# A change to a kernel

A Trainium2 kernel in Tile. Each change is traced through the code before it is run; then its result is given, and at the end why.

## The inputs

From the reference program:

~~~python
D_MODEL = 1024
BATCH = 1
SEQ = 256
DEPTH = 1
CHUNK = 64
CONV_CH = D_MODEL
CONV_K = 31
D_INNER = 2 * D_MODEL
HEAD_DIM = 64
N_HEADS = D_INNER // HEAD_DIM
N_GROUPS = 8
HEADS_PER_GROUP = N_HEADS // N_GROUPS
D_STATE = 128
SSM_CONV_K = 4
XBC_CH = D_INNER + 2 * N_GROUPS * D_STATE
FFN_HIDDEN = ((8 * D_MODEL // 3 + 255) // 256) * 256
RMS_EPS = 1e-6
LN_EPS = 1e-5
OFF_Z = 2 * CONV_CH
OFF_XBC = OFF_Z + D_INNER
OFF_DT = OFF_XBC + XBC_CH
OFF_GATE = OFF_DT + N_HEADS
IN_COLS = OFF_GATE + 2 * D_MODEL
LRU_HEADS = 16
LRU_HEAD_DIM = 64
D_LRU = LRU_HEADS * LRU_HEAD_DIM
SC_GROUPS = 8
SC_GROUP_DIM = 64
D_SC = SC_GROUPS * SC_GROUP_DIM
D_MIX = D_LRU + D_SC
D_IN = 2 * D_LRU + 3 * D_SC
LRU_CONV_WIDTH = 4
SC_CONV_WIDTH = 3
RG_C = 8.0
D_FF = 3 * D_MODEL
FFN_CONV_WIDTH = 3
EPS = 1e-6
_drawn_inputs = setup_inputs
def setup_inputs(seed=0):
    out = dict(first_inputs(seed))
    for name, value in second_inputs(seed + 1).items():
        if name != "x":
            out[name + "_2"] = value
    return out
def setup_inputs(seed=0):
    import zlib
    import numpy as np
    out = dict(_drawn_inputs(seed))
    spreads = {}
    factors = {'gate_b': 8.0,
     'glu_b': 4.783,
     'conv_ln_b': 5.726,
     'conv_pw_b': 3.452,
     'ssm_conv_b': 2.689,
     'norm1_g_2': 5.926,
     'lru_conv_b_2': 27.568,
     'lru_ba_2': 64.0,
     'lru_bx_2': 64.0,
     'norm2_g_2': 46.376,
     'final_g_2': 7.493}
    for name, (base, spread) in spreads.items():
        noise = np.random.default_rng([zlib.crc32(name.encode()), seed]).standard_normal(out[name].shape)
        drawn = base * np.exp(spread * noise) if base else spread * noise
        out[name] = jnp.asarray(drawn.astype(out[name].dtype))
    for name, factor in factors.items():
        out[name] = (out[name] * factor).astype(out[name].dtype)
    return out
~~~

## The kernel

This version passes the check below.

~~~python
from collections import deque
from contextlib import ExitStack, contextmanager
from functools import partial
import concourse.bass as bass
import concourse.tile as tile
from concourse import mybir
from concourse._compat import with_exitstack
F32 = mybir.dt.float32
F32R = mybir.dt.float32r
BF16 = mybir.dt.bfloat16
AF = mybir.ActivationFunctionType
ALU = mybir.AluOpType
PSUM = bass.MemoryType.PSUM
P = 128
T = 256
DM = 1024
FH = 2816
DFF = 3072
RMS_EPS = 1e-6
LN_EPS = 1e-5
OFF_Z, OFF_XBC, OFF_DT, OFF_GATE = 2048, 4096, 8192, 8224
AHEAD = 1
WARM = 8
DTLATE = 15.0
WHOLE = (0, 14, 38, 40)
ROUNDS = 1
VERBOSE = 0
MIX = 1.0
PIECE = 4
THIN = (56, 57, 58, 90, 91, 92, 110, 111, 112)
REST = 3.0
FINE = 1
UBUFS = 30
NPROD = (4, 4, 4, 4)
LATER = 200.0
RATE = 1.5
DELAY = 2
XLATE = 0.0
SOON = 20.0
TOL = 100.0
TABLE_US = 8.0
COLS = [
    ("mix_pre_g", 8), ("glu_b", 16), ("conv_dw_w", 31 * 8), ("conv_dw_b", 8),
    ("conv_ln_g", 8), ("conv_ln_b", 8), ("conv_pw_b", 8), ("ssm_conv_w", 4 * 32),
    ("ssm_conv_b", 32), ("gate_b", 16), ("d_skip", 16), ("ssm_norm_g", 16),
    ("dt_bias", 1), ("a_log", 1),
    ("lru_conv_w_2", 4 * 8), ("lru_conv_b_2", 8), ("lru_ba_2", 8), ("lru_bx_2", 8),
    ("lru_lambda_2", 8), ("sc_conv_w_2", 3 * 4), ("ffn_conv_w_2", 3 * 48),
]
COFF, _n = {}, 0
for _name, _w in COLS:
    COFF[_name] = _n
    _n += _w
NCOL = _n
K8 = [(0, 4), (4, 4)]
K12 = [(8, 4), (0, 4), (4, 4)]
K22 = [(0, 2)] + [(k, 4) for k in range(2, 22, 4)]
K24 = [(k, 4) for k in range(0, 24, 4)]
K_ID, K_LOW, K_MASK, K_E, K_SEL, K_N = 0, 128, 256, 384, 416, 432
def free_size(ap):
    n = 1
    for d in ap.shape[1:]:
        n *= d
    return n
def cost_ns(eng, method, args, kw):
    out = args[0]
    n = free_size(out)
    if eng == "pe":
        if method == "transpose":
            return 0.8333 * n
        lhs = args[1]
        if lhs.dtype == BF16:
            return 0.4167 * n
        if lhs.dtype == F32R:
            return (0.4167 if n >= 256 else 1.6667) * n
        return (1.6667 if free_size(lhs) > 64 else 0.9) * n
    if eng == "act":
        t = (51 if args[1].space == PSUM else 93) + 0.8333 * n
        t += 93 * sum(isinstance(kw.get(k), bass.AP) for k in ("bias", "scale"))
        return t + (92 if "accum_out" in kw else 0)
    if eng == "dve":
        if method == "scalar_tensor_tensor":
            return (129 if isinstance(args[2], bass.AP) else 67) + 1.042 * n
        if method == "tensor_scalar":
            return (129 if isinstance(args[2], bass.AP) else 67) + 0.52 * n
        if method in ("tensor_copy", "memset"):
            return 67 + 0.52 * n
        return 67 + (6.3 if method == "reciprocal" else 1.042) * n
    return 100 + 0.9 * n
class Op:
    __slots__ = ("i", "eng", "ns", "calls", "prio", "deps", "tiles", "func", "dma")
class Recorder:
    LATENCY = 130.0
    TABLES = {AF.Exp: 1, AF.Sigmoid: 2, AF.Silu: 3, AF.Gelu_apprx_tanh: 4, AF.Sqrt: 5}
    def __init__(self, nc):
        self.nc, self.ops, self.clock, self.offset, self.group = nc, [], 0.0, 0.0, None
        self.seen, self.open = {}, False
        self.tensors = {}
    def engine(self, key, eng):
        return Engine(self, key, eng)
    @contextmanager
    def shift(self, us):
        old, self.offset = self.offset, self.offset + us
        yield
        self.offset = old
    @contextmanager
    def block(self):
        self.open, self.group = True, None
        yield
        self.open, self.group = False, None
    def region(self, ap):
        t = ap.tensor
        row = 1
        for d in t.shape[1:]:
            row *= d
        if ap.space == PSUM:
            return (0, 128, 0, row)
        p, f = divmod(ap.offset, row)
        last = f + sum((n - 1) * s for s, n in ap.ap[1:])
        return (p, p + ap.ap[0][1], f, last + 1)
    def add(self, key, eng, method, args, kw):
        outs = [args[0]] + ([kw["accum_out"]] if "accum_out" in kw else [])
        ins = [x for x in (*args[1:], *(v for k, v in kw.items() if k != "accum_out")) if isinstance(x, bass.AP)]
        dma = method == "dma_start"
        ns = 60.0 if dma else cost_ns(key, method, args, kw)
        if self.open and self.group is not None:
            op = self.group
            op.ns += ns
        else:
            op = Op()
            op.i, op.eng, op.ns, op.calls, op.deps, op.tiles = len(self.ops), key, ns, [], set(), set()
            op.prio = self.clock + self.offset
            op.func = args[2] if key == "act" and not dma else None
            op.dma = 0
            self.ops.append(op)
            self.group = op
        if dma:
            op.dma = 4 * free_size(args[0]) * args[0].shape[0]
        op.calls.append((eng, method, args, kw))
        if key == "pe":
            self.clock += ns / 1000
        for aps, w in ((ins, False), (outs, True)):
            for ap in aps:
                t = ap.tensor
                if not hasattr(t, "tag_meta"):
                    continue
                self.tensors[t.name] = t
                op.tiles.add(t.name)
                r = self.region(ap)
                kept = []
                for o, q, ow in self.seen.setdefault(t.name, []):
                    hit = q[0] < r[1] and r[0] < q[1] and q[2] < r[3] and r[2] < q[3]
                    if hit and (w or ow) and o != op.i:
                        op.deps.add(o)
                    inside = r[0] <= q[0] and q[1] <= r[1] and r[2] <= q[2] and q[3] <= r[3]
                    if not (w and inside):
                        kept.append((o, q, ow))
                if (op.i, r, w) not in kept:
                    kept.append((op.i, r, w))
                self.seen[t.name] = kept
    def links(self):
        ops = self.ops
        self.succ = [[] for _ in ops]
        for o in ops:
            for d in o.deps:
                self.succ[d].append(o.i)
        self.uses, self.order, self.where = {}, {}, {}
        for o in ops:
            for t in sorted(o.tiles):
                if t not in self.uses:
                    self.where[t] = self.tensors[t].tag
                    self.order.setdefault(self.where[t], []).append(t)
                self.uses[t] = self.uses.get(t, 0) + 1
    def place(self, prio):
        ops, succ, where = self.ops, self.succ, self.where
        n = len(ops)
        users, order = dict(self.uses), {k: list(v) for k, v in self.order.items()}
        slots = {}
        for t, tag in where.items():
            slots.setdefault(tag, [(0.0, k, ()) for k in range(self.tensors[t].tag_meta.bufs)])
        wait = [len(o.deps) for o in ops]
        ready, end, start = [0.0] * n, [0.0] * n, [0.0] * n
        self.after = [[] for _ in ops]
        placed, mine_of, touched, number = set(), {}, {}, 1000
        free, able = {}, {}
        for o in ops:
            able.setdefault(o.eng, set())
            free[o.eng] = 0.0
            if not wait[o.i]:
                able[o.eng].add(o.i)
        table, dma_free = 0, 0.0
        out = []
        def slot_time(new):
            s = 0.0
            for tag in {where[t] for t in new}:
                mine = [t for t in new if where[t] == tag]
                earlier = min(order[tag].index(t) for t in mine)
                if len(slots[tag]) < earlier + len(mine):
                    return None
                s = max(s, sorted(slots[tag])[len(mine) - 1][0])
            return s
        while len(out) < n:
            best = None
            for e, ids in able.items():
                cand = []
                low = None
                for i in ids:
                    s = max(free[e], ready[i])
                    if best is not None and s > best[0] + TOL:
                        continue
                    if low is not None and s > low + TOL:
                        continue
                    new = [t for t in ops[i].tiles if t not in placed]
                    if new:
                        q = slot_time(new)
                        if q is None:
                            continue
                        s = max(s, q)
                    if low is None or s < low:
                        low = s
                    cand.append((s, i))
                pick = None
                for s, i in cand:
                    if s <= low + TOL:
                        p = prio[i]
                        if e == "act" and self.TABLES.get(ops[i].func, table) != table:
                            p += TABLE_US
                        if pick is None or (p, i) < pick[:2]:
                            pick = (p, i, s)
                if pick and (best is None or pick[2] < best[0]):
                    best = (pick[2], pick[1], e)
            if best is None:
                raise RuntimeError("no instruction can be placed")
            s, i, e = best
            o = ops[i]
            ns = o.ns
            if e == "act":
                f = self.TABLES.get(o.func)
                if f is not None and f != table:
                    table, ns = f, ns + 1283
                elif o.func == AF.Tanh and table in (0, 5):
                    table, ns = 1, ns + 1283
            start[i], free[e] = s, s + ns
            end[i] = s + ns
            if o.dma:
                dma_free = max(dma_free, s + 1500) + o.dma / 360
                end[i] = dma_free + 500
            able[e].discard(i)
            for t in o.tiles - placed:
                placed.add(t)
                tag = where[t]
                k = min(slots[tag])
                slots[tag].remove(k)
                order[tag].remove(t)
                for j in k[2]:
                    self.after[j].append(i)
            for t in o.tiles:
                users[t] -= 1
                touched.setdefault(t, []).append(i)
                if not users[t]:
                    number += 1
                    slots[where[t]].append((max(end[j] for j in touched[t]) + 50, number, tuple(touched[t])))
            for j in succ[i]:
                lat = 0.0 if ops[j].eng == e == "pe" else self.LATENCY
                ready[j] = max(ready[j], end[i] + lat)
                wait[j] -= 1
                if not wait[j]:
                    able[ops[j].eng].add(j)
            out.append(o)
        self.span, self.start, self.end_of = max(end), start, end
        return out
    def latest(self):
        ops, late, cursor = self.ops, {}, {}
        for o in sorted(ops, key=lambda o: (-self.end_of[o.i], -o.i)):
            t = cursor.get(o.eng, self.span)
            for j in self.succ[o.i]:
                t = min(t, late[j] - (0.0 if ops[j].eng == o.eng == "pe" else self.LATENCY))
            for j in self.after[o.i]:
                if j in late:
                    t = min(t, late[j] - 50)
            hold = self.end_of[o.i] - self.start[o.i]
            late[o.i] = t - hold
            cursor[o.eng] = t - (60.0 if o.dma else hold)
        return [late[o.i] / 1000 for o in ops]
    def schedule(self):
        self.links()
        prio = [o.prio for o in self.ops]
        best, out = None, None
        for k in range(ROUNDS):
            got = self.place(prio)
            if VERBOSE: print(k, self.span)
            if best is None or self.span < best:
                best, out, keep = self.span, got, (self.start, self.end_of)
            late = self.latest()
            prio = [MIX * l + (1 - MIX) * p for l, p in zip(late, prio)]
        self.span, (self.start, self.end_of) = best, keep
        return out
    def issue(self, call):
        eng, method, args, kw = call
        return getattr(eng, method)(*args, **kw)
    def run(self, tc):
        with tc.manual_schedule():
            for o in self.schedule():
                for call in o.calls:
                    self.issue(call)
class Engine:
    def __init__(self, rec, key, eng):
        self.rec, self.key, self.eng = rec, key, eng
    def __getattr__(self, method):
        return partial(self.put, method)
    def put(self, method, *args, **kw):
        self.rec.add(self.key, self.eng, method, args, kw)
@with_exitstack
def block_kernel(ctx: ExitStack, tc: tile.TileContext, a: dict, out: bass.AP):
    nc = tc.nc
    rec = Recorder(nc)
    act, dve, pe = rec.engine("act", nc.scalar), rec.engine("dve", nc.vector), rec.engine("pe", nc.tensor)
    sync, pool = rec.engine("sp", nc.sync), rec.engine("pool", nc.gpsimd)
    cp = ctx.enter_context(tc.tile_pool(name="cp", bufs=1))
    wp = ctx.enter_context(tc.tile_pool(name="wp", bufs=3))
    hp = ctx.enter_context(tc.tile_pool(name="hp", bufs=4))
    bp = ctx.enter_context(tc.tile_pool(name="bp", bufs=7))
    tp = ctx.enter_context(tc.tile_pool(name="tp", bufs=9))
    sp = ctx.enter_context(tc.tile_pool(name="sp", bufs=16))
    cvp = ctx.enter_context(tc.tile_pool(name="cvp", bufs=4))
    prp = ctx.enter_context(tc.tile_pool(name="prp", bufs=2))
    up = ctx.enter_context(tc.tile_pool(name="up", bufs=UBUFS))
    pa = ctx.enter_context(tc.tile_pool(name="pa", bufs=4, space=PSUM))
    pm = ctx.enter_context(tc.tile_pool(name="pm", bufs=4, space=PSUM))
    cnt = [0]
    def nm(s):
        cnt[0] += 1
        return f"{s}{cnt[0]}"
    def u(dt=F32, shape=(P, 2, T)):
        return up.tile(list(shape), dt, tag="u", name=nm("u"))
    def big(dt=F32, shape=(P, DM)):
        return bp.tile(list(shape), dt, tag="b", name=nm("b"))
    def row(dt=F32, shape=(64, T)):
        return tp.tile(list(shape), dt, tag="t", name=nm("t"))
    def small(n):
        return sp.tile([P, n], F32, tag="s", name=nm("s"))
    def acc():
        return pa.tile([P, 2, T], F32, tag="acc", name=nm("acc"))
    def misc(shape=(P, 2, T), dt=F32):
        return pm.tile(list(shape), dt, tag="m", name=nm("m"))
    def flat(t):
        return t.rearrange("p a b -> p (a b)")
    units = []
    def cols_unit(w, k0, nk, c0):
        units.append((nk, [(slice(0, 512), w[k0 * P:(k0 + nk) * P, c0:c0 + 512])]))
    def pair_unit(w, k0, nk, c0, c1):
        units.append((nk, [
            (slice(0, 256), w[k0 * P:(k0 + nk) * P, c0:c0 + 256]),
            (slice(256, 512), w[k0 * P:(k0 + nk) * P, c1:c1 + 256]),
        ]))
    w_in, w_in_2 = a["w_in"], a["w_in_2"]
    for g in range(4):
        for k in (0, 4):
            pair_unit(w_in, k, 4, 256 * g, 1024 + 256 * g)
    def w_in_group(c):
        for k in (0, 4):
            cols_unit(w_in, k, 4, c)
    for g in range(4):
        w_in_group(OFF_XBC + 2048 + 512 * g)
    for g in range(4):
        w_in_group(OFF_Z + 512 * g)
        w_in_group(OFF_XBC + 512 * g)
    for g in range(4):
        w_in_group(OFF_GATE + 512 * g)
    for g in range(2):
        for k in (0, 4, 8, 12):
            cols_unit(a["ssm_out_w"], k, 4, 512 * g)
    for g in range(2):
        for k in (0, 4):
            cols_unit(a["conv_pw_w"], k, 4, 512 * g)
    for k in (0, 4):
        for c in range(2):
            cols_unit(a["w_out"], k, 4, 512 * c)
    for g in range(11):
        for k in (0, 4):
            pair_unit(a["w_gate_up"], k, 4, 256 * g, FH + 256 * g)
    for k, n in K22:
        for c in range(2):
            cols_unit(a["w_down"], k, n, 512 * c)
    for c in (1024, 0, 512, 2560, 3072, 2048, 1536):
        for k in (0, 4):
            cols_unit(w_in_2, k, 4, c)
    for k, n in K12:
        for c in range(2):
            cols_unit(a["w_out_2"], k, n, 512 * c)
    for g in range(12):
        for k in (0, 4):
            pair_unit(a["w_up_2"], k, 4, 256 * g, DFF + 256 * g)
    for k, n in K24:
        for c in range(2):
            cols_unit(a["w_down_2"], k, n, 512 * c)
    wt = {}
    fine = set(THIN)
    issued, taken = [0], [0]
    def ahead(n):
        while issued[0] < min(n, len(units)):
            i = issued[0]
            nk, parts = units[i]
            raw = wp.tile([P, 4, 512], F32, tag="raw", name=f"raw{i}")
            if i in WHOLE:
                n = 2 if i == 0 else nk
                for k in range(0, nk, n):
                    for cs, src in parts:
                        sync.dma_start(raw[:, k:k + n, cs], src[k * P:(k + n) * P].rearrange("(k p) c -> p k c", p=P))
                wt[i] = (raw, None, nk)
                issued[0] += 1
                continue
            hi = wp.tile([P, 4, 512], F32R, tag="hi", name=f"hi{i}")
            lo = wp.tile([P, 4, 512], F32R, tag="lo", name=f"lo{i}")
            for cs, src in parts:
                sync.dma_start(raw[:, :nk, cs], src.rearrange("(k p) c -> p k c", p=P))
            n = PIECE if issued[0] not in fine else FINE
            for k in range(0, nk, n):
                ks = slice(k, min(k + n, nk))
                act.activation(hi[:, ks], raw[:, ks], AF.Copy)
                dve.tensor_tensor(lo[:, ks], raw[:, ks], hi[:, ks].bitcast(F32), ALU.subtract)
            wt[i] = (hi, lo, nk)
            issued[0] += 1
    def take():
        i = taken[0]
        taken[0] += 1
        ahead(i + 1 + AHEAD)
        return wt.pop(i)
    def fit(o, x):
        return o.rearrange("p (t n) -> p t n", t=2) if len(x.shape) == 3 else o
    def half(x, t):
        return x[:, t] if len(x.shape) == 3 else x[:, t * P:(t + 1) * P]
    steps, credit = deque(), [0.0]
    def hook():
        credit[0] += RATE
        while steps and credit[0] >= 1.0:
            steps.popleft()()
            credit[0] -= 1.0
        credit[0] = min(credit[0], RATE)
    def mm3(ps, lh, ll, rh, rl, start, stop):
        pe.matmul(ps, lh, rh, start=start, stop=False, skip_group_check=True)
        pe.matmul(ps, ll, rh, start=False, stop=False, skip_group_check=True)
        pe.matmul(ps, lh, rl, start=False, stop=stop, skip_group_check=True)
    def a_group(h, nu, hw=None):
        ps = (acc(), acc())
        for i in range(nu):
            hi, lo, nk = take()
            last = i == nu - 1
            if lo is None:
                for k in range(nk):
                    for b in range(2):
                        with rec.block():
                            for c in (2 * b, 2 * b + 1):
                                pe.matmul(ps[b][:, c % 2], hi[:, k, c * P:(c + 1) * P], hw[4 * i + k],
                                          start=i == 0 and k == 0 and c % 2 == 0, stop=last and k == nk - 1, skip_group_check=True)
                    hook()
                continue
            for c in range(4):
                cs = slice(c * P, (c + 1) * P)
                o = fit(ps[c // 2][:, c % 2], h[0][0])
                with rec.block():
                    for k in range(nk):
                        hh, hl = h[4 * i + k]
                        s0 = i == 0 and k == 0 and c % 2 == 0
                        pe.matmul(o, hi[:, k, cs], hh, start=s0, stop=False, skip_group_check=True)
                        pe.matmul(o, hi[:, k, cs], hl, start=False, stop=False, skip_group_check=True)
                with rec.block():
                    for k in range(nk):
                        pe.matmul(o, lo[:, k, cs], h[4 * i + k][0], start=False, stop=last and k == nk - 1, skip_group_check=True)
                hook()
        return ps
    def b_part(o, w, h, k0, t, first, last):
        hi, lo, nk = w
        with rec.block():
            for k in range(nk):
                hh, hl = h[k0 + k]
                pe.matmul(o, half(hh, t), hi[:, k], start=first and k == 0, stop=False, skip_group_check=True)
                pe.matmul(o, half(hl, t), hi[:, k], start=False, stop=False, skip_group_check=True)
        with rec.block():
            for k in range(nk):
                pe.matmul(o, half(h[k0 + k][0], t), lo[:, k], start=False, stop=last and k == nk - 1, skip_group_check=True)
    def b_pair(h):
        w = [take(), take()]
        ps = [flat(acc()) for _ in range(2)]
        for t in range(2):
            for i in range(2):
                b_part(ps[t], w[i], h, 4 * i, t, i == 0, i == 1)
        return ps
    def b_all(h, k_units, done):
        ps = [[flat(acc()) for _ in range(2)] for _ in range(2)]
        for i, (k0, _) in enumerate(k_units[:-1]):
            for c in range(2):
                w = take()
                for t in range(2):
                    b_part(ps[t][c], w, h, k0, t, i == 0, False)
        w = [take(), take()]
        warm = small(1)
        act.activation(warm, w[0][0][:, 0, 0:1].bitcast(F32), AF.Sqrt, scale=0.0)
        for t in range(2):
            for c in range(2):
                b_part(ps[t][c], w[c], h, k_units[-1][0], t, False, True)
            done(t, ps[t])
    def split(src):
        hi, lo = u(F32R), u(F32R)
        act.activation(hi, src, AF.Copy)
        dve.tensor_tensor(lo, src, hi.bitcast(F32), ALU.subtract)
        return [(hi[:, i], lo[:, i]) for i in range(2)]
    def new_h():
        hi, lo = [[hp.tile([P, 2, 4, P], F32R, tag="h", name=nm("h")) for _ in range(2)] for _ in range(2)]
        return hi, lo, [(hi[k // 4][:, :, k % 4], lo[k // 4][:, :, k % 4]) for k in range(8)]
    xt = [big(), big()]
    kc = cp.tile([P, K_N], F32, name="kc")
    pc = cp.tile([P, NCOL], F32, name="pc")
    sync.dma_start(kc[:, :P], a["consts"][:, :P])
    act.dma_start(xt[0], a["x"][:P, :])
    sync.dma_start(xt[1], a["x"][P:, :])
    act.dma_start(pc[:, :8], a["cols"][:, :8])
    ahead(1)
    sync.dma_start(kc[:, P:], a["consts"][:, P:])
    sync.dma_start(pc[:, 8:], a["cols"][:, 8:])
    def col(name, i, rows=P):
        return pc[:rows, COFF[name] + i:COFF[name] + i + 1]
    ident = kc[:, K_ID:K_ID + P]
    low = kc[:, K_LOW:K_LOW + P]
    ones = cp.tile([P, P], F32, name="ones")
    dve.memset(ones, 1.0)
    eps = cp.tile([P, 3], F32, name="eps")
    dve.memset(eps[:, 0:1], RMS_EPS)
    dve.memset(eps[:, 1:2], LN_EPS)
    dve.memset(eps[:, 2:3], 4.0 * RMS_EPS)
    idb = cp.tile([P, P], BF16, name="idb")
    mkb = cp.tile([P, 2, P], BF16, name="mkb")
    er = cp.tile([64, 32], F32R, name="er")
    def rstd_of(ss, n, scale, e=0):
        sd, rs = small(n), small(n)
        act.activation(sd, ss, AF.Sqrt, bias=eps[:, e:e + 1], scale=scale)
        dve.reciprocal(rs, sd)
        return rs
    def sum_sq(dst, src):
        junk = u(F32, (P, 512))
        act.activation(junk, src, AF.Square, accum_out=dst)
    def norm_col(parts, e=0):
        ss, s1 = small(2), small(1)
        for c in range(2):
            sum_sq(ss[:, c:c + 1], parts[c])
        dve.tensor_tensor(s1, ss[:, 0:1], ss[:, 1:2], ALU.add)
        return rstd_of(s1, 1, 1.0 / DM, e)
    def diag(rs):
        d = row(F32, (P, P))
        dve.tensor_scalar(d, ident, rs, None, ALU.mult)
        return d
    def put_t(src, hi, lo, c, t, dg=None):
        ps = misc((P, 4, P))
        for k in range(4):
            x = src[:, k * P:(k + 1) * P]
            if dg is None:
                pe.transpose(ps[:, k], x, ident)
            else:
                pe.matmul(ps[:, k], x, dg, start=True, stop=True, skip_group_check=True)
        act.activation(hi[c][:, t], ps, AF.Copy)
        dve.tensor_tensor(lo[c][:, t], ps, hi[c][:, t].bitcast(F32), ALU.subtract)
    def softplus(dst, v, mk):
        e, rc, z, z2, q, mx = mk(), mk(), mk(), mk(), mk(), mk()
        act.activation(e, v, AF.Abs)
        act.activation(e, e, AF.Exp, scale=-1.0)
        dve.tensor_scalar(rc, e, 2.0, None, ALU.add)
        dve.reciprocal(rc, rc)
        dve.tensor_tensor(z, e, rc, ALU.mult)
        dve.tensor_tensor(z2, z, z, ALU.mult)
        dve.tensor_scalar(q, z2, 1.0 / 15.0, None, ALU.mult)
        for c in (13.0, 11.0, 9.0, 7.0, 5.0, 3.0):
            dve.scalar_tensor_tensor(q, q, 1.0 / c, z2, ALU.add, ALU.mult)
        dve.scalar_tensor_tensor(q, q, 1.0, z, ALU.add, ALU.mult)
        dve.tensor_scalar(mx, v, 0.0, None, ALU.max)
        dve.scalar_tensor_tensor(dst, q, 2.0, mx, ALU.mult, ALU.add)
    def load_row(name):
        r = big()
        sync.dma_start(r, a[name].to_broadcast([P, DM]))
        return r
    act.activation(small(1), eps[:, 0:1], AF.Sqrt)
    ps = acc()
    for _ in range(WARM):
        pe.matmul(ps[:, 0, :P], ones, ones, start=True, stop=True)
    hw = [big(F32, (P, 4, T)) for _ in range(2)]
    hh, hl = [[hp.tile([P, 4, T], F32R, tag="h", name=nm("h")) for _ in range(2)] for _ in range(2)]
    xp = [misc() for _ in range(4)]
    ss, s1 = small(3), small(1)
    act.activation(big(), xt[0], AF.Square, accum_out=ss[:, 0:1])
    sum_sq(ss[:, 1:2], xt[1][:, :512])
    dve.scalar_tensor_tensor(u(F32, (P, 512)), xt[1][:, 512:], 1.0, xt[1][:, 512:], ALU.mult, ALU.mult, accum_out=ss[:, 2:3])
    for t in range(2):
        for k in range(8):
            pe.transpose(xp[k // 2][:, k % 2, t * P:(t + 1) * P], xt[t][:, k * P:(k + 1) * P], ident)
    rs = [rstd_of(ss[:, 0:1], 1, 1.0 / DM)]
    dve.tensor_tensor(s1, ss[:, 1:2], ss[:, 2:3], ALU.add)
    rs.append(rstd_of(s1, 1, 1.0 / DM))
    rb = acc()
    for t in range(2):
        pe.matmul(rb[:, 0, t * P:(t + 1) * P], rs[t].to_broadcast([P, P]), ident, start=True, stop=True, skip_group_check=True)
    for i in range(4):
        xg = u()
        for c in range(2):
            g = col("mix_pre_g", 2 * i + c)
            if c:
                dve.tensor_scalar(xg[:, c], xp[i][:, c], g, None, ALU.mult)
            else:
                act.activation(xg[:, c], xp[i][:, c], AF.Copy, scale=g)
        j, ks = i // 2, slice(2 * i % 4, 2 * i % 4 + 2)
        dve.tensor_tensor(hw[j][:, ks], xg, rb[:, 0].unsqueeze(1).to_broadcast([P, 2, T]), ALU.mult)
        act.activation(hh[j][:, ks], hw[j][:, ks], AF.Copy)
        dve.tensor_tensor(hl[j][:, ks], hw[j][:, ks], hh[j][:, ks].bitcast(F32), ALU.subtract)
    h = [(hh[k // 4][:, k % 4], hl[k // 4][:, k % 4]) for k in range(8)]
    hw = [hw[k // 4][:, k % 4] for k in range(8)]
    with rec.shift(DTLATE):
        dve.tensor_copy(idb, ident)
        for r in range(2):
            dve.tensor_copy(mkb[:, r], kc[:, K_MASK:K_MASK + P])
        act.activation(er, kc[:64, K_E:K_E + 32], AF.Copy)
        wd, wdh, wdl = big(F32, (P, 8, P)), big(F32R, (P, 8, P)), big(F32R, (P, 8, P))
        pool.memset(wd, 0.0)
        for r in range(2):
            sync.dma_start(wd[:, :, 32 * r:32 * r + 32], w_in[:, OFF_DT:OFF_DT + 32].rearrange("(k p) c -> p k c", p=P))
        act.activation(wdh, wd, AF.Copy)
        dve.tensor_tensor(wdl, wd, wdh.bitcast(F32), ALU.subtract)
        ps = misc()
        for k in range(8):
            mm3(fit(ps[:, 0], h[k][0]), wdh[:, k], wdl[:, k], h[k][0], h[k][1], k == 0, k == 7)
        dv, dt, adt, acs = row(), row(), row(), row()
        act.activation(dv, ps[:64, 0], AF.Identity, bias=col("dt_bias", 0, 64))
        softplus(dt, dv, row)
        an = small(1)
        act.activation(an[:64], col("a_log", 0, 64), AF.Exp)
        dve.tensor_scalar(adt, dt, an[:64], -1.0, ALU.mult, ALU.mult)
        for c in range(2):
            cs = slice(c * P, (c + 1) * P)
            dve.tensor_tensor_scan(acs[:, cs], ones[:64], adt[:, cs], 0.0, ALU.mult, ALU.add)
        ah = row(F32R)
        act.activation(ah, acs, AF.Copy)
        st = cp.tile([64, 3, P], F32R, name="st")
        for seg, c in ((0, 1), (1, 0), (2, 1)):
            cs = slice(c * P, (c + 1) * P)
            dve.tensor_copy(st[:32, seg], ah[:32, cs].bitcast(F32))
            dve.tensor_tensor(st[32:64, seg], acs[32:64, cs], ah[32:64, cs].bitcast(F32), ALU.subtract)
        ps = misc((P, 6, 32))
        for i, (src, c) in enumerate(((dt, 0), (dt, 1), (acs, 1), (acs, 0), (adt, 0))):
            pe.transpose(ps[:, i], src[:32, c * P:(c + 1) * P], ident[:32, :32])
        tok = cp.tile([P, 5, 32], F32, name="tok")
        dve.tensor_copy(tok, ps[:, :5])
        bias = cp.tile([P, 3, 32], F32, name="bias")
        dve.tensor_scalar(bias[:, 0:2], tok[:, 2:4], -1.0, None, ALU.mult)
        ps = misc((P, 1, 32))
        pe.matmul(ps[:, 0], low, tok[:, 4], start=True, stop=True)
        dve.tensor_copy(bias[:, 2], ps[:, 0])
    cv, v = [], []
    def tap(k, ct):
        y, x = cv[ct // 2][:, ct % 2], v[ct // 2][:, ct % 2]
        w = col("conv_dw_w", 31 * ct + k)
        if k == 30:
            act.activation(y, x, AF.Identity, scale=w, bias=col("conv_dw_b", ct))
        else:
            s = 30 - k
            dve.scalar_tensor_tensor(y[:, s:], x[:, :T - s], w, y[:, s:], ALU.mult, ALU.add)
    def tap2(k, i):
        s = 30 - k
        pr = prp.tile([P, 2, T], F32, tag="pr", name=nm("pr"))
        for c in range(2):
            act.activation(pr[:, c, s:], v[i][:, c, :T - s], AF.Copy, scale=col("conv_dw_w", 31 * (2 * i + c) + k))
        dve.tensor_tensor(cv[i][:, :, s:], cv[i][:, :, s:], pr[:, :, s:], ALU.add)
    def conv_taps(i):
        cv.append(cvp.tile([P, 2, T], F32, tag="cv", name=nm("cv")))
        for k in range(30, -1, -1):
            if k < 30 and (k * NPROD[i]) // 30 != ((k + 1) * NPROD[i]) // 30:
                tap2(k, i)
            else:
                tap(k, 2 * i)
                tap(k, 2 * i + 1)
    for g in range(4):
        pv, pg = a_group(h, 2, hw)
        sg, vt = u(), u()
        for c in range(2):
            act.activation(sg[:, c], pg[:, c], AF.Sigmoid, bias=col("glu_b", 8 + 2 * g + c))
        for c in range(2):
            dve.scalar_tensor_tensor(vt[:, c], pv[:, c], col("glu_b", 2 * g + c), sg[:, c], ALU.add, ALU.mult)
        v.append(vt)
        with rec.shift(LATER):
            conv_taps(g)
    xbc = {}
    def xbc_group(g):
        for b, ps in enumerate(a_group(h, 2, hw)):
            y = u()
            for c in range(2):
                ct = 4 * g + 2 * b + c
                w = [col("ssm_conv_w", 4 * ct + k) for k in range(4)]
                act.activation(y[:, c], ps[:, c], AF.Identity, scale=w[3], bias=col("ssm_conv_b", ct))
            for k in (2, 1, 0):
                for c in range(2):
                    s = 3 - k
                    dve.scalar_tensor_tensor(y[:, c, s:], ps[:, c, :T - s], col("ssm_conv_w", 4 * (4 * g + 2 * b + c) + k),
                                             y[:, c, s:], ALU.mult, ALU.add)
            o = u()
            with rec.shift(XLATE):
                act.activation(o, y, AF.Silu)
            xbc[2 * g + b] = o
    live = {}
    def ssd_prep(g):
        xs = xbc[g]
        bt, ct = xbc[8 + g // 2][:, g % 2], xbc[12 + g // 2][:, g % 2]
        pg = misc((P, 512))
        pe.matmul(pg[:, 0:128], bt[:, P:], ct[:, P:], start=True, stop=True, skip_group_check=True)
        pe.matmul(pg[:, 128:384], bt[:, :P], ct, start=True, stop=True, skip_group_check=True)
        gs = u(F32, (P, 512))
        act.activation(gs[:, :384], pg[:, :384], AF.Copy)
        px = misc()
        for c in range(2):
            for s in range(2):
                pe.transpose(px[:, s, c * P:(c + 1) * P], xs[:, c, s * P:(s + 1) * P], ident)
        xd = u()
        for s in range(2):
            for r in range(4):
                hs = slice(64 * r, 64 * r + 64)
                act.activation(xd[:, s, hs], px[:, s, hs], AF.Copy, scale=tok[:, s, 4 * g + r:4 * g + r + 1])
        live[g] = (gs, xd)
    def ssd_a(g, r):
        hd = 4 * g + r
        pd = misc((P, 512))
        pe.matmul(pd[:, :384], er[:, hd:hd + 1].to_broadcast([64, P]), flat(st), start=True, stop=False, skip_group_check=True)
        pe.matmul(pd[:, :256], idb, flat(mkb), start=False, stop=True, skip_group_check=True)
        d = u(F32, (P, 512))
        for i in range(3):
            ss = slice(i * P, (i + 1) * P)
            act.activation(d[:, ss], pd[:, ss], AF.Exp, bias=bias[:, i, hd:hd + 1])
        dve.tensor_tensor(d[:, :384], d[:, :384], live[g][0][:, :384], ALU.mult)
        live[g, r] = d
    def ssd_b(g, r):
        if r == 0:
            live[g, "y"] = misc()
        py, xd, m = live[g, "y"], live[g][1], live.pop((g, r))
        o = py[64 * (r % 2):64 * (r % 2) + 64, r // 2]
        hs = slice(64 * r, 64 * r + 64)
        pe.matmul(o, xd[:, 0, hs], m[:, 128:384], start=True, stop=False, skip_group_check=True)
        pe.matmul(o[:, P:], xd[:, 1, hs], m[:, 0:128], start=False, stop=True, skip_group_check=True)
    def ssd_end(g):
        xs, py = xbc[g], live.pop((g, "y"))
        live.pop(g)
        for c in range(2):
            dve.scalar_tensor_tensor(xs[:, c], xs[:, c], col("d_skip", 2 * g + c), py[:, c], ALU.mult, ALU.add)
        dve.tensor_tensor(xs, xs, zt[g], ALU.mult)
    def ssd_steps(g):
        a, b = [partial(ssd_a, g, r) for r in range(4)], [partial(ssd_b, g, r) for r in range(4)]
        return [partial(ssd_prep, g), a[0], a[1], b[0], a[2], b[1], a[3], b[2], b[3], partial(ssd_end, g)]
    hy = [None] * 16
    def ssd_norm(g0):
        ps = misc()
        for g in range(g0, g0 + 4):
            sq = u()
            act.activation(sq, xbc[g], AF.Square)
            for c in range(2):
                pe.matmul(ps[:4, 0], kc[:, K_SEL + 4 * (g - g0):K_SEL + 4 * (g - g0) + 4], sq[:, c],
                          start=g == g0 and c == 0, stop=g == g0 + 3 and c == 1)
        sd, rs = row(F32, (4, T)), row(F32, (4, T))
        act.activation(sd, ps[:4, 0], AF.Sqrt, bias=eps[:4, 0:1], scale=1.0 / 256)
        dve.reciprocal(rs, sd)
        live["rs", g0] = rs
    def ssd_scale(g):
        pb = misc()
        pe.matmul(pb[:, 0], ident[:4, g % 4:g % 4 + 1].to_broadcast([4, P]), live["rs", g // 4 * 4], start=True, stop=True)
        for c in range(2):
            dve.scalar_tensor_tensor(xbc[g][:, c], xbc[g][:, c], col("ssm_norm_g", 2 * g + c), pb[:, 0], ALU.mult, ALU.mult)
        hy[2 * g:2 * g + 2] = split(xbc[g])
    gt = []
    half_b = small(16)
    dve.tensor_scalar(half_b, pc[:, COFF["gate_b"]:COFF["gate_b"] + 16], 0.5, None, ALU.mult)
    def gate_group(g):
        for b, ps in enumerate(a_group(h, 2, hw)):
            o = u()
            for c in range(2):
                act.activation(o[:, c], ps[:, c], AF.Tanh, scale=0.5, bias=half_b[:, 4 * g + 2 * b + c:4 * g + 2 * b + c + 1])
            if g < 2:
                act.activation(o, o, AF.Identity, bias=ones[:, 0:1])
            gt.append(o)
    zt = []
    def z_group(g):
        for ps in a_group(h, 2, hw):
            z = u()
            act.activation(z, ps, AF.Silu)
            zt.append(z)
    for g in range(4, 8):
        xbc_group(g)
    for g in range(4):
        z_group(g)
        xbc_group(g)
        steps.extend([lambda: None] * DELAY + ssd_steps(2 * g) + ssd_steps(2 * g + 1))
        if g % 2 == 1:
            steps.append(partial(ssd_norm, 2 * g - 2))
            steps.extend(partial(ssd_scale, i) for i in range(2 * g - 2, 2 * g + 2))
    for g in range(4):
        gate_group(g)
    while steps:
        steps.popleft()()
    ps = misc()
    for ct in range(8):
        pe.matmul(ps[:, 0], ones, cv[ct // 2][:, ct % 2], start=ct == 0, stop=ct == 7)
    mu = row(F32, (P, T))
    act.activation(mu, ps[:, 0], AF.Copy, scale=1.0 / DM)
    ps = misc()
    for i in range(4):
        dve.tensor_tensor(cv[i], cv[i], mu.unsqueeze(1).to_broadcast([P, 2, T]), ALU.subtract)
        sq = u()
        act.activation(sq, cv[i], AF.Square)
        for c in range(2):
            pe.matmul(ps[:, 0], ones, sq[:, c], start=i == 0 and c == 0, stop=i == 3 and c == 1)
    sd, rs = row(F32, (P, T)), row(F32, (P, T))
    act.activation(sd, ps[:, 0], AF.Sqrt, bias=eps[:, 1:2], scale=1.0 / DM)
    dve.reciprocal(rs, sd)
    hc = []
    for i in range(4):
        dve.tensor_tensor(cv[i], cv[i], rs.unsqueeze(1).to_broadcast([P, 2, T]), ALU.mult)
        for c in range(2):
            act.activation(cv[i][:, c], cv[i][:, c], AF.Silu, scale=col("conv_ln_g", 2 * i + c), bias=col("conv_ln_b", 2 * i + c))
        hc.extend(split(cv[i]))
    for g in range(2):
        for b, ps in enumerate(a_group(hy, 4, [xbc[k // 2][:, k % 2] for k in range(16)])):
            o = gt[4 + 2 * g + b]
            dve.scalar_tensor_tensor(o, o, 1.0, ps, ALU.add, ALU.mult)
    hm = []
    for g in range(2):
        for b, ps in enumerate(a_group(hc, 2, [cv[k // 2][:, k % 2] for k in range(8)])):
            i = 2 * g + b
            o = gt[i]
            for c in range(2):
                dve.scalar_tensor_tensor(o[:, c], ps[:, c], col("conv_pw_b", 2 * i + c), o[:, c], ALU.add, ALU.mult)
            dve.tensor_tensor(o, o, gt[4 + i], ALU.add)
            hm.extend(split(o))
    def load_rows(*names):
        return [load_row(n) for n in names]
    def mixed_in(post, pre, x, e=0):
        pg, g = load_rows(post, pre)
        xg = [big(), big()]
        for t in range(2):
            dve.tensor_tensor(xg[t], x[t], g, ALU.mult)
        dve.tensor_tensor(g, pg, g, ALU.mult)
        hi, lo, h = new_h()
        rn = [None, None]
        def done(t, ps):
            with rec.shift(-SOON):
                rs = norm_col(ps, e)
                for c in range(2):
                    cs = slice(512 * c, 512 * c + 512)
                    y = u(F32, (P, 512))
                    dve.scalar_tensor_tensor(y, ps[c], rs, g[:, cs], ALU.mult, ALU.mult)
                    dve.tensor_tensor(xg[t][:, cs], xg[t][:, cs], y, ALU.add)
                    put_t(xg[t][:, cs], hi, lo, c, t)
            with rec.shift(REST):
                for c in range(2):
                    cs = slice(512 * c, 512 * c + 512)
                    y = u(F32, (P, 512))
                    dve.scalar_tensor_tensor(y, ps[c], rs, pg[:, cs], ALU.mult, ALU.mult)
                    dve.tensor_tensor(x[t][:, cs], x[t][:, cs], y, ALU.add)
                rn[t] = norm_col([x[t][:, :512], x[t][:, 512:]])
        return done, h, rn
    done, h, rn = mixed_in("mix_post_g", "ffn_pre_g", xt, 2)
    b_all(hm, K8, done)
    f = []
    for g in range(11):
        ps = b_pair(h)
        sg = u()
        for t in range(2):
            act.activation(sg[:, t], ps[t][:, :T], AF.Silu, scale=rn[t])
            dve.scalar_tensor_tensor(sg[:, t], ps[t][:, T:], rn[t], sg[:, t], ALU.mult, ALU.mult)
        pf = misc()
        for c in range(2):
            for t in range(2):
                pe.transpose(pf[:, c, t * P:(t + 1) * P], sg[:, t, c * P:(c + 1) * P], ident)
        f.extend(split(pf))
    c8, lam = small(8), small(8)
    dve.tensor_scalar(lam, pc[:, COFF["lru_lambda_2"]:COFF["lru_lambda_2"] + 8], -1.0, None, ALU.mult)
    softplus(c8, lam, lambda: small(8))
    dve.tensor_scalar(c8, c8, -8.0, None, ALU.mult)
    done, h, rn = mixed_in("ffn_post_g", "norm1_g_2", xt)
    b_all(f, K22, done)
    bd = []
    for w in range(2):
        for i in range(2):
            t_ = u(F32, (P, 4, P))
            sync.dma_start(t_, a["lru_w"][w, 4 * i:4 * i + 4].rearrange("k p c -> p k c"))
            bd.append(t_)
    def gate_half():
        ps = b_pair(h)
        o = [u(F32, (P, 512)) for _ in range(2)]
        for t in range(2):
            act.activation(o[t], ps[t], AF.Gelu_apprx_tanh, scale=rn[t])
        return o
    gg = [gate_half()]
    rb = row(F32, (P, T))
    ps = misc()
    for t in range(2):
        pe.matmul(ps[:, 0, t * P:(t + 1) * P], ones, diag(rn[t]), start=True, stop=True, skip_group_check=True)
    dve.tensor_copy(rb, ps[:, 0])
    rb2 = row(F32, (P, T))
    dve.tensor_tensor(rb2, rb, rb, ALU.mult)
    def both(r):
        return r.unsqueeze(1).to_broadcast([P, 2, T])
    xl = []
    for g in range(2):
        for b, ps in enumerate(a_group(h, 2)):
            z, y = u(), u()
            dve.tensor_tensor(z, ps, both(rb), ALU.mult)
            for c in range(2):
                ct = 4 * g + 2 * b + c
                act.activation(y[:, c], z[:, c], AF.Identity, scale=col("lru_conv_w_2", 4 * ct + 3), bias=col("lru_conv_b_2", ct))
            for k in (2, 1, 0):
                for c in range(2):
                    s = 3 - k
                    dve.scalar_tensor_tensor(y[:, c, s:], z[:, c, :T - s], col("lru_conv_w_2", 4 * (4 * g + 2 * b + c) + k),
                                             y[:, c, s:], ALU.mult, ALU.add)
            xl.append(y)
    la, ea, hx = [None] * 4, [None] * 4, []
    def lru_gates(i):
        pr, pi = misc(), misc()
        for c in range(2):
            ct = 2 * i + c
            pe.matmul(pr[:, c], bd[ct // 4][:, ct % 4], xl[i][:, c], start=True, stop=True, skip_group_check=True)
            pe.matmul(pi[:, c], bd[2 + ct // 4][:, ct % 4], xl[i][:, c], start=True, stop=True, skip_group_check=True)
        r, ig = u(), u()
        for c in range(2):
            act.activation(r[:, c], pr[:, c], AF.Sigmoid, bias=col("lru_ba_2", 2 * i + c))
            act.activation(ig[:, c], pi[:, c], AF.Sigmoid, bias=col("lru_bx_2", 2 * i + c))
        dve.tensor_tensor(xl[i], xl[i], ig, ALU.mult)
        dve.tensor_tensor(r, r, c8[:, 2 * i:2 * i + 2].unsqueeze(2).to_broadcast([P, 2, T]), ALU.mult)
        la[i] = r
    def lru_decay(i):
        e, a2 = u(), u()
        act.activation(e, la[i], AF.Exp)
        act.activation(la[i], la[i], AF.Tanh)
        act.activation(a2, e, AF.Square)
        dve.scalar_tensor_tensor(la[i], a2, 1.0, la[i], ALU.add, ALU.mult)
        ea[i] = e
    def lru_input(i):
        act.activation(la[i], la[i], AF.Sqrt, scale=-1.0)
        dve.tensor_tensor(xl[i], xl[i], la[i], ALU.mult)
        for c in range(2):
            dve.tensor_tensor_scan(la[i][:, c], ea[i][:, c], xl[i][:, c], 0.0, ALU.mult, ALU.add)
    def lru_out(i):
        pg = misc()
        for c in range(2):
            k = (2 * i + c) % 4
            for t in range(2):
                pe.transpose(pg[:, c, t * P:(t + 1) * P], gg[i // 2][t][:, k * P:(k + 1) * P], ident)
        dve.tensor_tensor(la[i], la[i], pg, ALU.mult)
        hx.extend(split(la[i]))
    for i in range(4):
        steps.append(partial(lru_gates, i))
    for i in range(4):
        steps.append(partial(lru_decay, i))
    for i in range(4):
        steps.append(partial(lru_input, i))
    cc = []
    for ps in a_group(h, 2):
        o = u()
        dve.tensor_tensor(o, ps, both(rb2), ALU.mult)
        cc.append(o)
    cy = []
    for b, ps in enumerate(a_group(h, 2)):
        dve.tensor_tensor(cc[b], ps, cc[b], ALU.mult)
        y = u()
        for c in range(2):
            ct = 2 * b + c
            act.activation(y[:, c], cc[b][:, c], AF.Identity, scale=col("sc_conv_w_2", 3 * ct + 2))
            for k in (1, 0):
                s = 2 - k
                dve.scalar_tensor_tensor(y[:, c, s:], cc[b][:, c, :T - s], col("sc_conv_w_2", 3 * ct + k), y[:, c, s:], ALU.mult, ALU.add)
        cy.append(y)
    hs = []
    for b, ps in enumerate(a_group(h, 2)):
        dve.tensor_tensor(cy[b], ps, cy[b], ALU.mult)
        dve.tensor_tensor(cy[b], cy[b], both(rb), ALU.mult)
        hs.extend(split(cy[b]))
    gg.append(gate_half())
    while steps:
        steps.popleft()()
    for i in range(4):
        lru_out(i)
    hx = hx + hs
    hi, lo, h = new_h()
    gr, = load_rows("norm2_g_2")
    def done2(t, ps):
        with rec.shift(-SOON):
            xg = big()
            for c in range(2):
                cs = slice(512 * c, 512 * c + 512)
                dve.tensor_tensor(xt[t][:, cs], ps[c], xt[t][:, cs], ALU.add)
            rs = norm_col([xt[t][:, :512], xt[t][:, 512:]])
            for c in range(2):
                cs = slice(512 * c, 512 * c + 512)
                dve.tensor_tensor(xg[:, cs], xt[t][:, cs], gr[:, cs], ALU.mult)
            d = diag(rs)
            for c in range(2):
                put_t(xg[:, 512 * c:512 * c + 512], hi, lo, c, t, d)
    b_all(hx, K12, done2)
    f = []
    for g in range(12):
        if g == 0:
            ps, pt = b_pair(h), [misc(), misc()]
            for t in range(2):
                y = u(F32, (P, 512))
                act.activation(y, ps[t], AF.Copy)
                for b in range(2):
                    for c in range(2):
                        pe.transpose(pt[b][:, c, t * P:(t + 1) * P], y[:, (2 * b + c) * P:(2 * b + c + 1) * P], ident)
            ps = pt
        else:
            ps = a_group(h, 2)
        ys = []
        for b in range(2):
            y = u()
            for c in range(2):
                act.activation(y[:, c], ps[b][:, c], AF.Identity, scale=col("ffn_conv_w_2", 3 * (24 * b + 2 * g + c) + 2))
            for k in (1, 0):
                for c in range(2):
                    s = 2 - k
                    dve.scalar_tensor_tensor(y[:, c, s:], ps[b][:, c, :T - s], col("ffn_conv_w_2", 3 * (24 * b + 2 * g + c) + k),
                                             y[:, c, s:], ALU.mult, ALU.add)
            ys.append(y)
        act.activation(ys[0], ys[0], AF.Gelu_apprx_tanh)
        dve.tensor_tensor(ys[0], ys[0], ys[1], ALU.mult)
        f.extend(split(ys[0]))
    gr, = load_rows("final_g_2")
    def done3(t, ps):
        y = big()
        with rec.shift(-SOON):
            for c in range(2):
                cs = slice(512 * c, 512 * c + 512)
                dve.tensor_tensor(xt[t][:, cs], ps[c], xt[t][:, cs], ALU.add)
            rs = norm_col([xt[t][:, :512], xt[t][:, 512:]])
            for c in range(2):
                cs = slice(512 * c, 512 * c + 512)
                dve.tensor_tensor(y[:, cs], xt[t][:, cs], gr[:, cs], ALU.mult)
            act.activation(y[:, :512], y[:, :512], AF.Copy, scale=rs)
            act.dma_start(out[t * P:(t + 1) * P, :512], y[:, :512])
            dve.tensor_scalar(y[:, 512:], y[:, 512:], rs, None, ALU.mult)
            sync.dma_start(out[t * P:(t + 1) * P, 512:], y[:, 512:])
    b_all(f, K24, done3)
    rec.run(tc)
_BIG = ["w_in", "conv_pw_w", "ssm_out_w", "w_out", "w_gate_up", "w_down", "w_in_2", "w_out_2", "w_up_2", "w_down_2"]
_ROWS = ["mix_post_g", "ffn_pre_g", "ffn_post_g", "norm1_g_2", "norm2_g_2", "final_g_2"]
_TAPS = {"conv_dw_w": 31, "ssm_conv_w": 4, "lru_conv_w_2": 4, "sc_conv_w_2": 3, "ffn_conv_w_2": 3}
def kernel(**inputs):
    import numpy as _np
    import concourse.bacc as _bacc
    import concourse.tile as _tile
    from concourse import mybir as _mybir
    from concourse.bass_utils import run_bass_kernel_spmd as _run
    ins = {k: _np.asarray(v) for k, v in inputs.items()}
    arrays = {"x": ins["x"].reshape(T, DM)}
    for n in _BIG:
        arrays[n] = ins[n][0]
    for n in _ROWS:
        arrays[n] = ins[n].reshape(1, DM)
    cols = _np.zeros((P, NCOL), _np.float32)
    for n, w in COLS:
        v = ins[n].reshape(ins[n].shape[1:])
        o = COFF[n]
        if n in _TAPS:
            k = _TAPS[n]
            cols[:, o:o + w] = v.reshape(k, w // k, P).transpose(2, 1, 0).reshape(P, w)
        elif n in ("dt_bias", "a_log"):
            cols[:32, o] = v
            cols[32:64, o] = v
        elif n == "d_skip":
            cols[:, o:o + w] = _np.repeat(v, 64).reshape(w, P).T
        else:
            cols[:, o:o + w] = v.reshape(w, P).T
    arrays["cols"] = cols
    lru = _np.zeros((2, 8, P, P), _np.float32)
    for i, n in enumerate(("lru_wa_2", "lru_wx_2")):
        w = ins[n][0]
        for b in range(8):
            lru[i, b, :64, :64] = w[2 * b]
            lru[i, b, 64:, 64:] = w[2 * b + 1]
    arrays["lru_w"] = lru
    i = _np.arange(P)
    k = _np.zeros((P, K_N), _np.float32)
    k[:, K_ID:K_ID + P] = i[:, None] == i[None, :]
    k[:, K_LOW:K_LOW + P] = i[:, None] > i[None, :]
    k[:, K_MASK:K_MASK + P] = _np.where(i[:, None] > i[None, :], -1e30, 0.0)
    k[:, K_E:K_E + 32] = (i[:, None] % 32) == _np.arange(32)[None, :]
    for g in range(4):
        k[:, K_SEL + 5 * g] = 1.0
    arrays["consts"] = k
    nc = _bacc.Bacc("TRN2", target_bir_lowering=False, num_devices=1)
    aps, feed = {}, {}
    for n, v in arrays.items():
        v = _np.ascontiguousarray(v)
        feed[f"in_{n}"] = v
        aps[n] = nc.dram_tensor(f"in_{n}", v.shape, _mybir.dt.from_np(v.dtype), kind="ExternalInput").ap()
    o = nc.dram_tensor("out_0", (T, DM), F32, kind="ExternalOutput").ap()
    with _tile.TileContext(nc) as tc:
        block_kernel(tc, aps, o)
    r = _run(nc, [feed], core_ids=[0])
    return r.results[0]["out_0"].reshape(1, T, DM)
~~~

## The check

Each version is built for the chip and then run in the instruction-level simulator with its race detector on. The run must end, and the outputs must be finite and agree with the reference within bounds. A version can fail by a data race, a semaphore race, a deadlock, NaN or inf, wrong values, a read of memory that it has not written, or a refusal by the build. The simulator fills memory that was never written with NaN and refuses most reads of bytes that still belong to an earlier tile. Tile gives a tile its slot at its first write; tiles of one tag take their slots in the order in which the code first writes them, while other ready work may be reordered; a deadlock over slots is found when the kernel is built.

## Change 1, to the kernel above

~~~diff
--- before.py
+++ after.py
@@ -114,10 +114,24 @@
         for d in t.shape[1:]:
             row *= d
         if ap.space == PSUM:
-            return (0, 128, 0, row)
+            return (0, 128, ((0, row),))
         p, f = divmod(ap.offset, row)
-        last = f + sum((n - 1) * s for s, n in ap.ap[1:])
-        return (p, p + ap.ap[0][1], f, last + 1)
+        dims = [(n, s) for n, s in ap.ap[1:]]
+        runs = 1
+        while dims and runs * dims[0][0] <= 16:
+            runs *= dims.pop(0)[0]
+        outer = [(n, s) for n, s in ap.ap[1:]][:len(ap.ap) - 1 - len(dims)]
+        starts = [f]
+        for n, s in outer:
+            starts = [x + i * s for x in starts for i in range(n)]
+        size = 1 + sum((n - 1) * s for n, s in ((n, s) for n, s in dims))
+        return (p, p + ap.ap[0][1], tuple((x, x + size) for x in starts))
+    @staticmethod
+    def hit(a, b):
+        return a[0] < b[1] and b[0] < a[1] and any(x < v and u < y for x, y in a[2] for u, v in b[2])
+    @staticmethod
+    def inside(a, b):
+        return b[0] <= a[0] and a[1] <= b[1] and all(any(u <= x and y <= v for u, v in b[2]) for x, y in a[2])
     def add(self, key, eng, method, args, kw):
         outs = [args[0]] + ([kw["accum_out"]] if "accum_out" in kw else [])
         ins = [x for x in (*args[1:], *(v for k, v in kw.items() if k != "accum_out")) if isinstance(x, bass.AP)]
@@ -149,11 +163,9 @@
                 r = self.region(ap)
                 kept = []
                 for o, q, ow in self.seen.setdefault(t.name, []):
-                    hit = q[0] < r[1] and r[0] < q[1] and q[2] < r[3] and r[2] < q[3]
-                    if hit and (w or ow) and o != op.i:
+                    if (w or ow) and o != op.i and self.hit(q, r):
                         op.deps.add(o)
-                    inside = r[0] <= q[0] and q[1] <= r[1] and r[2] <= q[2] and q[3] <= r[3]
-                    if not (w and inside):
+                    if not (w and self.inside(q, r)):
                         kept.append((o, q, ow))
                 if (op.i, r, w) not in kept:
                     kept.append((op.i, r, w))
~~~

### Trace

1. The diff, hunk by hunk.
   - Hunk 1 rewrites `region`. PSUM tiles still give one whole-row interval, now nested. SBUF tiles give a tuple of intervals built from `ap.ap[1:]`. It adds two static methods, `hit` and `inside`.
   - Hunk 2, in `add`, replaces the inline overlap and containment tests with `self.hit(q, r)` and `self.inside(q, r)`.
   - No pool, tag, bank, shape or engine instruction is altered directly. What changes is `op.deps`, and through it the order in which `place` emits every instruction.

2. `hit` first. `a[0] < b[1] and b[0] < a[1]` is partition overlap, and `any(x < v and u < y ...)` is overlap of any interval pair. `inside(q, r)` demands that q's partitions lie in r's and that each interval of q lies in some interval of r, which drops old entries only when covered. The argument order matches the old `hit` and `inside`. For PSUM, `((0, row),)` overlaps itself always, so PSUM dependencies are as before. These parts close, provided the SBUF intervals cover the bytes.

3. Do they? The removed line is `sum((n - 1) * s for s, n in ap.ap[1:])`: each pair is unpacked as step, then count. The kept `ap.ap[0][1]` also takes the partition count from position 1. The new line is `dims = [(n, s) for n, s in ap.ap[1:]]`, which unpacks the same pair with the names reversed: `n` is the step and `s` is the count. `outer` is built the same way. Nothing swaps them back.

4. Hand run on a contiguous slice, pair [1, 128], at offset f.
   - `runs * dims[0][0]` is 1 * 1, at most 16, so the pair is popped and `outer` is [(1, 128)].
   - `starts` becomes `[f + 0 * 128]`, since `range(1)` has one trip.
   - `dims` is empty, so `size = 1`.
   - The region is [f, f+1) instead of [f, f+128).

   Every unit-step slice with one free dimension is recorded as its first element only.

5. Hand run on a [P, 2, 256] view with pairs [256, 2], [1, 256]. 256 exceeds 16, nothing is popped, `size = 1 + 255*2 + 0 = 511`. That misses only the last element of 512. For `raw[:, :4, 0:256]`, pairs [512, 4], [1, 256], `size = 1 + 511*4 = 2045`, wide enough to catch the reads `hi[:, k, cs]`, whose recorded element is k*512 + c*128, at most 1920. So the weight units and the `h` tiles keep their dependencies. The danger lies with flat slices.

6. Is a lost edge harmful by itself? Tile derives its own dependencies from the order that `run` issues, so a consumer issued after its producer still waits. Example: `xt[0]` is written as [0, 1) and the transpose of `xt[0][:, 256:384]` is recorded at [256, 257). The edge is gone, but the DMA starts at 0 on `act`, while the transpose still needs `ident`, whose DMA ends later than 1500 ns. The DMA is emitted first, so that case closes. Harm needs two conflicting accesses that `place` emits in the wrong order, such as a consumer before its producer.

7. Candidates are consumers left with no dependency at all. `act.activation(er, kc[:64, K_E:K_E + 32], AF.Copy)` reads `kc` at offset 384, recorded [384, 385). The writers of `kc` are `kc[:, :P]`, recorded [0, 1), and `kc[:, P:]`, recorded [128, 129). Neither hits. `er` is a fresh tile in `cp` with its own tag and slot. So this instruction has `wait` 0 and `ready` 0.

8. When is it placed? The `sp` queue costs 60 ns per DMA:
   - `kc[:, :P]` at 0, `xt[1]` at 60;
   - the four pieces of unit 0 (`n = 2`, two parts) at 120, 180, 240, 300;
   - `kc[:, P:]` at 360, `pc[:, 8:]` at 420.

   The `act` queue has `xt[0]` at 0 and `pc[:, :8]` at 60, then is free at 120. There the early `Sqrt` on `eps` is not ready: `ones` memset ends near 134, the `eps[:, 0:1]` memset near 201, plus 130 latency gives about 331, above 120 + `TOL` = 220. The activations on `xt` wait for DMAs.

9. So at 120 the `act` candidates are the `er` copy and other orphans, such as `act.activation(an[:64], col("a_log", 0, 64), AF.Exp)`, whose `pc` column is not offset 0 or 8. The `er` copy has priority about 15 from `DTLATE`; the `Exp` bears `TABLE_US` more. `place` takes the engine with the smallest start: 120 precedes the sync start of 360. The `er` copy is therefore emitted before the only DMA that writes columns 128 to 431 of `kc`. A priority tie or swap does not help, since either orphan reads unloaded columns.

10. Does Tile repair that? In issue order the read of `kc[:64, 384:416]` now precedes the write. Tile can only order the later DMA after the read. The bytes read were never written. `ROUNDS = 1`, so no later pass replaces the order.

11. Remaining places, briefly.
    - `dve.tensor_copy(mkb[:, r], kc[:, K_MASK:...])` at offset 256 is also without an edge.
    - The second `tensor_tensor_scan` reads `adt[:, 128:256]`, recorded [128, 129), while `adt` is written as [0, 1). It can be emitted before `adt` exists once the slots of tag "t" allow.
    - `st` reads `ah[:32, P:]` with no edge to the copy that makes `ah`.
    - `y[:, s:]` against a whole flat `y[:, c]` loses its edges in the convolutions as well.

12. Weighing. The reversed pair is certain, and the `er` read is reached on the fixed order within the first few placements. No race is expected, because Tile still orders what it is issued. Wrong values, NaN (unwritten `kc` and `pc` columns) and a slot deadlock are possible later consequences. The first fault met is a read of memory that nothing has written yet. Forecast: failure by reading unwritten bytes, with NaN from the same read the nearest alternative.

Verdict before the run: it reads memory that it has not written, or goes out of bounds (chance of passing: 2 in 100).

### Result

The version read memory that it had not written, or went out of bounds.

~~~text
RuntimeError: Attempt to read data for sbuf tensor kc_90 (id: 8) accessed memory that's uninitialized
~~~

## Trying a fix

Step 3 names the reversed pair, and steps 7 to 9 reach `kc`, the tensor in the message `kc_90`, through the `er` copy. The repair must unpack step, then count, in both `dims` and `outer`; `size` then already multiplies count minus one by step.

~~~diff
--- before.py
+++ after.py
@@ -117,9 +117,9 @@
             return (0, 128, ((0, row),))
         p, f = divmod(ap.offset, row)
-        dims = [(n, s) for n, s in ap.ap[1:]]
+        dims = [(n, s) for s, n in ap.ap[1:]]
         runs = 1
         while dims and runs * dims[0][0] <= 16:
             runs *= dims.pop(0)[0]
-        outer = [(n, s) for n, s in ap.ap[1:]][:len(ap.ap) - 1 - len(dims)]
+        outer = [(n, s) for s, n in ap.ap[1:]][:len(ap.ap) - 1 - len(dims)]
         starts = [f]
         for n, s in outer:
~~~

A slice with pair [1, 128] now gives [f, f+128), and a [256, 2], [1, 256] view gives two runs of 256. The `er` read at 384 to 416 meets the `kc[:, P:]` DMA, so its edge returns. The remaining risk is a new order: strided views now lose only false edges, which may move slot use in `place` towards a deadlock. `slot_time` still keeps room for earlier tiles of a tag, so a pass is likely. Chance of passing: 88 in 100.

The patched version passed the check.

The pass confirms the try's cause and its patch; the patched version was not run on a chip. The patch cures the fault and keeps the change's split intervals. Abutting starts stay separate, so `inside` may keep an older entry that a write covers in several pieces; that edge repeats an order already recorded. The message names `kc` but no instruction, so the `er` copy rests on the trace's placement.

## Why change 1 failed

The deciding rule is in the code: `add` must order every two accesses of different `Op`s that truly overlap and of which at least one writes, by an edge or a chain of edges, because `schedule` reorders on those edges and Tile orders accesses only as they are then issued. Before the change, the unpacking `for s, n in` in `region` protected these reads. A chip would be harmed too (not run): by the code, `er` would copy whatever SBUF held before the DMA.

The trace in hindsight. The forecast was right, by the right cause. Step 3 decided it; steps 7 to 10 carried it to `kc`.

Step 8 is false in "180, 240, 300;" and "`kc[:, P:]` at 360, `pc[:, 8:]` at 420". Unit 0's pieces are recorded as [0, 1023), [256, 1279), [1024, 2047) and [1280, 2303). Each overlaps the one before, so each later piece waits for a DMA to end. `ahead(1)` also reassigns `n` and records units 1 to 3. The first parts of units 1 and 2 take 180 and 240, and unit 3 lacks a `raw` slot. `kc[:, P:]` recounts to 300 and `pc[:, 8:]` to 360. Step 9's "sync start of 360" repeats the error; 120 still precedes 300. Step 9's "priority about 15" leaves out the clock: the `pe` work recorded before the `er` copy adds 3.84, so its priority is about 18.8, and the choice is the same.

The result settles the unwritten `kc` read. Step 11's lost edges were not separately run; the patched version restores them.

To carry over. When a change rewrites how access patterns become recorded intervals for a reordering scheduler, check the [step, count] unpacking by computing one flat slice's interval. Then look for an access that has lost its edge to an overlapping access where either one writes; here it is a reader with no edge to the DMA that fills its tile.
